# A change to a kernel

A Trainium2 kernel in raw Bass. Each change is traced through the code before it is run; then its result is given, and at the end why.

## The inputs

From the reference program:

~~~python
D_MODEL = 1024
BATCH = 1
SEQ = 256
DEPTH = 1
MIX_WIDTH = D_MODEL
CONV_CH = MIX_WIDTH // 2
RWKV_CH = MIX_WIDTH - CONV_CH
RWKV_HEAD = 64
RWKV_HEADS = RWKV_CH // RWKV_HEAD
CONV_WIDTH = 31
LORA_W = 64
LORA_A = 64
LORA_G = 128
RWKV_PROJ = 3 * RWKV_CH + LORA_W + LORA_A + LORA_G
IN_PROJ = 2 * CONV_CH + RWKV_PROJ
RWKV_SPLITS = [RWKV_CH, 2 * RWKV_CH, 3 * RWKV_CH, 3 * RWKV_CH + LORA_W, 3 * RWKV_CH + LORA_W + LORA_A]
PEER_HEADS = 8
PEER_NKEYS = 128
PEER_EXPERTS = PEER_NKEYS * PEER_NKEYS
PEER_DQ = 256
PEER_TOPK = 16
PEER_CHUNK = 128
RMS_EPS = 1e-6
LN_EPS = 1e-5
GN_EPS = 64e-5
F32 = jnp.float32
HEAD_DIM = 128
DSA_HEADS = 4
MOBA_HEADS = 4
IDX_HEADS = 8
IDX_DIM = 64
DSA_TOPK_MAX = 256
MOBA_BLOCK = 256
MOBA_TOPK = 3
D_FF = -(-8 * D_MODEL // 768) * 256
ROPE_THETA = 10000.0
EPS = 1e-6
NEG = -1e30
DSA_Q_BLOCK = 128
MOBA_Q_BLOCK = 32
DSA_W = DSA_HEADS * HEAD_DIM
MOBA_W = MOBA_HEADS * HEAD_DIM
IN_W = sum(IN_SIZES)
N_MOD = 6
def setup_inputs(seed=0):
    out = dict(first_inputs(seed))
    for name, value in second_inputs(seed + 1).items():
        if name != "x":
            out[name + "_2"] = value
    return out
def setup_inputs(seed=0):
    import zlib
    import numpy as np
    out = dict(_drawn_inputs(seed))
    spreads = {}
    factors = {'norm_mix_g': 4.509,
     'conv_dw_b': 5.268,
     'conv_ln_w': 6.759,
     'conv_ln_b': 6.914,
     'rwkv_w2': 2.905,
     'rwkv_a0': 4.147,
     'rwkv_k_k': 3.416,
     'rwkv_k_a': 3.591,
     'rwkv_gn_w': 7.424,
     'rwkv_gn_b': 7.369,
     'norm_ffn_g': 8.0,
     'g_mix_norm_2': 5.077,
     'g_ffn_norm_2': 4.07,
     'g_q_dsa_2': 8.0,
     'g_k_dsa_2': 8.0,
     'g_q_moba_2': 8.0,
     'g_k_moba_2': 8.0}
    for name, (base, spread) in spreads.items():
        noise = np.random.default_rng([zlib.crc32(name.encode()), seed]).standard_normal(out[name].shape)
        drawn = base * np.exp(spread * noise) if base else spread * noise
        out[name] = __import__('jax').numpy.asarray(drawn.astype(out[name].dtype))
    for name, factor in factors.items():
        out[name] = (out[name] * factor).astype(out[name].dtype)
    return out
~~~

## The kernel

This version passes the check below. Parts that the changes do not touch are left out, as marked.

~~~python
from contextlib import ExitStack
import numpy as np
import concourse.bass as bass
from concourse import mybir
ALU = mybir.AluOpType
ACT = mybir.ActivationFunctionType
F32 = mybir.dt.float32
U32 = mybir.dt.uint32
F32R = mybir.dt.float32r
AX_X = mybir.AxisListType.X
P = 128
D = 1024
KT = D // P
T = 256
TT = T // P
CH = 512
CT = CH // P
TAPS = 31
NPROJ = 14
C = 64
NC = T // C
HEADS, NKEYS, TOPK = 8, 128, 16
NSEL = HEADS * TOPK
# ... lines 24 to 30 left out
RING = 4
SLOT = KT * 512
GRING = 8
# ... lines 34 to 39 left out
for _name, _w in VECS:
# ... lines 41 to 46 left out
for _name, _w in CONSTS:
    CCOL[_name] = (_n, _w)
    _n += _w
# ... lines 50 to 61 stand in the diff
        o, w = CCOL[name]
        c[:, o:o + w] = a
    r = np.arange(P)[:, None] % C
# ... lines 65 to 95 left out
def build(nc, xT_in, vecs_in, consts_in, slots_in, experts_in, out):
    with ExitStack() as ctx:
        def sb(name, shape, dt=F32):
            return ctx.enter_context(nc.sbuf_tensor(name, shape, dt))
        def sem(name):
            return ctx.enter_context(nc.semaphore(name))
        psum = [ctx.enter_context(nc.psum_tensor(f"bank{i}", [P, 512], F32)) for i in range(8)]
# ... lines 103 to 105 left out
        uT = sb("uT", [P, KT, T])
        mixT = sb("mixT", [P, KT, T])
        vec = sb("vec", [P, NVEC])
        con = sb("con", [P, NCONST])
        mod1 = sb("mod1", [P, 48])
        mod2 = sb("mod2", [P, 48])
        gain = sb("gain", [P, 4, KT])
        csil = sb("csil", [P, 2, KT, 32])
        rstd = sb("rstd", [P, T])
        epsc = sb("epsc", [P, 4])
        ARENA = 28300
        arena_at = -(-nc.sbuf_base // 32) * 32
        arena = sb("arena", [P, ARENA])
# ... lines 119 to 130 left out
        def cst(name):
            o, w = CCOL[name]
            return con[:, o:o + w]
        def vcol(name, j=0, n=1):
            return vec[:, VCOL[name] + j:VCOL[name] + j + n]
        ident, ones, bones = cst("ident"), cst("ones"), cst("bones")
        slot_loaded = [sem(f"slot_loaded{i}") for i in range(RING)]
        slot_used = [sem(f"slot_used{i}") for i in range(RING)]
        def slot(n, width=512, kts=KT, rounded=False):
            return (ring_r if rounded else ring)[:, n % RING, 0:kts * width].rearrange("p (k n) -> p k n", k=kts)
        def wait_slot(eng, n):
            eng.wait_ge(slot_loaded[n % RING], 16 * (n // RING + 1))
        def free_slot(ins, n):
            ins.then_inc(slot_used[n % RING], 1)
        def load_slots(eng, first, last):
            for n in range(first, min(last, NSLOTS)):
                if n >= RING:
                    eng.wait_ge(slot_used[n % RING], n // RING)
                eng.dma_start(ring[:, n % RING, :], slots_in[n]).then_inc(slot_loaded[n % RING], 16)
        def after(name, part=None):
            o, w = SLOTS[name]
            return o + (w if part is None else part) + RING
# ... lines 153 to 161 left out
        seq_v, seq_a, seq_g = sem("seq_v"), sem("seq_a"), sem("seq_g")
        chains = {}
        def chain(key, eng, s):
            if key not in chains:
                chains[key] = Chain(eng, s)
            chains[key].eng = eng
            return chains[key]
# ... lines 169 to 189 stand in the diff
        def act_mod_row(act, q):
            act.wait_ge(gv_row, q + 1)
# ... lines 192 to 198 stand in the diff
                if q > first:
                    pe_mod_cols(pe, q - 1)
            pe_mod_cols(pe, last - 1)
        c_ready, c_zero, in_ready = sem("c_ready"), sem("c_zero"), sem("in_ready")
        with nc.Block() as block:
            @block.sync
            def _(sp):
                sp.dma_start(vec[:], vecs_in).then_inc(in_ready, 16)
                load_slots(sp, 0, 2)
                sp.dma_start(con[:], consts_in).then_inc(in_ready, 16)
                sp.dma_start(xT[:], xT_in).then_inc(in_ready, 16)
# ... lines 210 to 219 left out
            def _(pe):
                pe.wait_ge(c_ready, 2)
                pe_mod(pe, 0, 4)
# ... lines 223 to 230 left out
                v(dve.tensor_tensor(mod1[:, 0:16], psum[7][:, 0:16], vcol("ada_b", 0, 16), ALU.add))
# ... lines 232 to 282 left out
            def _(act):
                act_squares(act, lambda k: None)
            @block.tensor
            def _(pe):
                pe_sum_squares(pe)
# ... lines 288 to 328 left out
            def dve_lo(self, dve, i):
                if i < len(self.pieces):
                    dve.wait_ge(split_hi, self.base + i + 1)
                    dve.tensor_tensor(self.weights(i, True), self.weights(i), self.hi[:, i % self.buffers],
                                      ALU.subtract).then_inc(split_lo, 1)
# ... lines 334 to 354 left out
        LEAD = 3
# ... lines 356 to 361 left out
        win = Split([(SLOTS["w_in"][0] + s, 512, col, i) for i, (s, col) in enumerate(w_in_tiles[:SPLIT])],
                    KT, uT, 10496, in_mm)
        with nc.Block() as block:
            @block.sync
            def _(sp):
                load_slots(sp, after("ada"), after("ada2"))
            @block.gpsimd
            def _(pool):
                pool.memset(pB[:, :, 0:1], 0.0).then_inc(in_zero, 1)
                pool.memset(ypad[:, :, 0:TAPS - 1], 0.0).then_inc(in_zero, 1)
# ... lines 372 to 457 left out
        B0 = 8960
# ... lines 459 to 474 left out
        with nc.Block() as block:
            @block.sync
            def _(sp):
                load_slots(sp, after("ada2"), after("ada3"))
# ... lines 479 to 578 left out
            def _(pe):
                n = SLOTS["lora"][0]
                wait_slot(pe, n)
                lora = ring[:, n % RING, :]
                pe.wait_ge(rw["th"], 1)
                pe.wait_ge(rw["sg"], 1)
                def col(ct):
# ... lines 586 to 622 left out
        def bdm(at):
            return area(at, CT, P)
        names = ["Po", "Q", "QT", "N", "RB", "RK", "tb", "tk"]
        mat = {n: bdm(i * 512) for i, n in enumerate(names)}
        RP, WM = ([area(4608 + (2 * j + i) * 1024, CT, 2, P) for j in range(2)] for i in range(2))
        Ss = area(4096, CT, C)
        Vs = area(4352, CT, C)
        Us = area(B0 + 18448, CT, C)
        Rn = area(B0 + 18704, CT, C)
        st = area(B0 + 18960, 3, NC, CT)
        yT = T0
        Ybd = uT[:, :, :].rearrange("p a (d x) -> p (a d) x", d=2).rearrange("p (c e) x -> p c e x", c=NC)
        yn = area(B0 + 17424, NC, CT, C)
        sq = area(512, NC, CT, C)
        rc_mm, rc_ev, rc_zero, rc_half, rc_sum, rc_var, rc_sd = (sem(f"rc_{x}") for x in ("mm", "ev", "zero", "half", "sum", "var", "sd"))
        def two(bank, n=P):
            return psum[bank][:, 0:2 * n].rearrange("p (c x) -> p c x", c=2)
        class Steps:
            (G1, G3, G2, TV, P2, M2, TB, TK, L1R, L1W, L2R, L2W, L3R, L3W, RN, Q_, QT_, Z_, Q2T, Y_, U_, S_,
             Y) = range(23)
            COUNT = 2 * 23
        S = Steps
        NEEDS = {S.P2: S.G3, S.M2: S.G3, S.L1R: S.M2, S.L1W: S.M2, S.L2R: S.L1W, S.L2W: S.L1W, S.L3R: S.L2W,
# ... lines 646 to 648 left out
        with nc.Block() as block:
            @block.gpsimd
            def _(pool):
# ... lines 652 to 656 left out
                for a in (RP[0][:, :, 0, :], WM[0][:, :, 0, :], RP[1][:, :, 1, :], WM[1][:, :, 1, :]):
                    g(pool.memset(a[0:64, :, C:P], 0.0))
# ... lines 659 to 675 stand in the diff
                            for j in range(2):
                                for i, (l, r_) in enumerate(terms):
# ... lines 678 to 714 left out
                    products(S.Y_, [(m("Po"), part(RP[0], 0))])
                    products(S.U_, [(part(RP[1], 0), lambda ct: Rn[:, ct, :])], C)
# ... lines 717 to 730 stand in the diff
                for c in range(NC):
# ... lines 732 to 738 stand in the diff
                        s = H[head]
                        return dve.tensor_tensor(dst[s, tiles(h), head * C:head * C + C], two(bank, width)[s, :, off:off + C],
                                                 cst(mask)[s].unsqueeze(1).to_broadcast([64, 2, C]), ALU.mult)
                    def last(ins):
                        ins.then_inc(rc_ev, 1)
                    def copy(k, dst):
                        for h in HALVES:
                            last(dve.tensor_copy(dst[:, tiles(h)], two(begin(k, h))))
# ... lines 747 to 811 left out
                bc = [P, NC * CT, C]
# ... lines 813 to 827 left out
                for c in range(NC):
                    dve.wait_ge(rc_mm, NC * S.COUNT + c + 1)
# ... lines 830 to 833 left out
                dve.wait_ge(rc_ev, NC * (S.COUNT + 2))
                for ct in range(CT):
                    v(dve.tensor_scalar(yT[:, ct, :], yT[:, ct, :], vcol("rwkv_gn_w", ct), vcol("rwkv_gn_b", ct),
# ... lines 837 to 848 stand in the diff
                           squares=True):
            mm, ev = sem(tag + "_mm"), sem(tag + "_ev")
            s0 = SLOTS[name][0]
            sp3 = Split([(s0 + s, width, col, i) for i, (s, col) in enumerate(tiles)], kts, rhs, at, mm, buffers,
                        x_split)
            with nc.Block() as block:
                @block.sync
                def _(sp):
                    load_slots(sp, *load)
                @block.tensor
                def _(pe):
                    for i in range(len(tiles)):
                        sp3.pe_products(pe, i, psum[i][:, 0:T], wait_x=not x_split).then_inc(mm, 1)
# ... lines 862 to 864 left out
                def _(act):
# ... lines 866 to 870 left out
                    for i in range(len(tiles)):
                        sp3.act_hi(act, i + LEAD)
                        if squares:
                            act.wait_ge(ev, i + 1)
                            act.activation(uT[:, i, :], xT[:, i, :], ACT.Square).then_inc(nm_sq, 1)
                @block.vector
                def _(dve):
# ... lines 878 to 882 left out
                    for i, (s, _) in enumerate(tiles):
                        sp3.dve_lo(dve, i + LEAD)
                        dve.wait_ge(mm, i + 1)
                        dve.scalar_tensor_tensor(xT[:, i, :], psum[i][:, 0:T], gates[:, i:i + 1], xT[:, i, :],
                                                 ALU.mult, ALU.add).then_inc(ev, 1)
# ... lines 888 to 978 stand in the diff
                            if op is not ops[0]:
                                dve.wait_ge(tk_ready, count[0] - n + 1)
                            op(j).then_inc(tk_ready, 1)
                            count[0] += 1
                    dve.wait_ge(tk_ready, count[0])
                def top16(src, wrk, vals, inds, n):
                    lanes([lambda j: dve.max(vals(j)[:, 0:8], src(j)),
                           lambda j: dve.max_index(inds(j)[:, 0:8], vals(j)[:, 0:8], src(j)),
# ... lines 987 to 1131 stand in the diff
                for tt in range(TT):
                    for h in range(2):
                        act.copy(ptok[:, tt, 512 * h:512 * h + 512], psum[2 * tt + h][:, :]).then_inc(px_ev, 1)
                act_squares(act, lambda k: act.wait_ge(px_out, k + 1))
            @block.tensor
            def _(pe):
                pe.wait_ge(px_ev, 2 * TT)
# ... lines 1139 to 1147 left out
            def _(dve):
                for k in range(KT):
                    dve.wait_ge(px_mm, k // 2 + 1)
                    dve.scalar_tensor_tensor(xT[:, k, :], psum[4 + k // 2][:, (k % 2) * T:(k % 2 + 1) * T],
                                             mod1[:, 40 + k:41 + k], xT[:, k, :], ALU.mult, ALU.add).then_inc(px_out, 1)
# ... lines 1153 to 1156 left out
            def _(act):
                act.wait_ge(nm_ms, norms[0] + 1)
                inverse_root(act, rstd[:], psum[0][:, 0:T], 1.0 / D, epsc[:, 0:1], nm_rstd,
                             2 * norms[0] + 1).then_inc(nm_rstd, 1)
                act_squares(act, lambda k: act.wait_ge(nm_n, KT * norms[0] + k + 1))
            @block.vector
            def _(dve):
                dve.wait_ge(nm_rstd, 2 * norms[0] + 2)
                for k in range(KT):
                    dve.scalar_tensor_tensor(xT[:, k, :], xT[:, k, :], vcol("final_g", k), rstd[:],
                                             ALU.mult, ALU.mult).then_inc(nm_n, 1)
            @block.tensor
            def _(pe):
                norms[0] += 1
                pe_sum_squares(pe)
# ... lines 1172 to 1179 left out
        def item(kind, s, col, dst, func=ACT.Copy, scale=1.0):
# ... lines 1181 to 1191 left out
        i2_mm, i2_ev = sem("i2_mm"), sem("i2_ev")
        i2_feat = [n for n, it in enumerate(items) if it[0] == "feat"]
        wi2 = Split([(SLOTS["w_in2"][0] + items[n][1], 512, items[n][2], n) for n in i2_feat], KT, uT, 11552, i2_mm)
# ... lines 1195 to 1201 stand in the diff
                for n, (kind, s, col, *_) in enumerate(items):
                    if n == 0 or items[n - 1][1] != s:
                        wait_slot(pe, s0 + s)
# ... lines 1205 to 1207 left out
                    if kind == "feat":
                        wi2.pe_products(pe, i2_feat.index(n), bank[:, 0:T]).then_inc(i2_mm, 1)
# ... lines 1210 to 1221 left out
            def _(act):
                s0 = SLOTS["w_in2"][0]
# ... lines 1224 to 1233 left out
            def _(dve):
                mix2_norm.dve(dve, wi2)
                for i in range(LEAD, len(i2_feat)):
                    wi2.dve_lo(dve, i)
# ... lines 1238 to 1261 left out
                    act.sem_inc(slot_used[(SLOTS["gates"][0] + n // 4) % RING], 1)
# ... lines 1263 to 1397 left out
        at = {x: sem("at_" + x) for x in ("s", "sm", "max", "exp", "rec", "p", "t", "pT", "o", "oT")}
# ... lines 1399 to 1403 left out
            def _(sp):
                load_slots(sp, after("w_in2"), after("gates"))
# ... lines 1406 to 1486 left out
            def _(sp):
                load_slots(sp, after("gates"), after("w_br"))
            @block.tensor
            def _(pe):
                for n in range(16):
                    if n >= 8:
                        pe.wait_ge(br_ev, n - 7)
                    wbr.pe_products(pe, n, psum[n % 8][:, 0:T], 4 * (n // 8)).then_inc(br_mm, 1)
            @block.scalar
            def _(act):
                wbr.act_start(act)
                for n in range(LEAD, 16):
                    wbr.act_hi(act, n)
# ... lines 1500 to 1528 left out
            def _(sp):
                load_slots(sp, after("w_out2"), after("w_gu"))
# ... lines 1531 to 1578 left out
        out_done = sem("out_done")
        with nc.Block() as block:
            @block.sync
            def _(sp):
                sp.dma_start(out, xT[:]).then_inc(out_done, 16)
                sp.wait_ge(out_done, 16)
STOP = None
def kernel(**inputs):
    import concourse.bacc as bacc
    from concourse.bass_utils import run_bass_kernel_spmd
    w = {k: np.asarray(v) for k, v in inputs.items()}
# ... lines 1590 to 1596 stand in the diff
    def fill(name, a, width=512):
        s0, n = SLOTS[name]
# ... lines 1599 to 1605 left out
    tiles(SLOTS["w_in"][0] + 5, np.concatenate([wi, np.zeros((D, 256), np.float32)], axis=1))
    s = SLOTS["lora"][0]
    slots[s, 0:64, 0:CH] = w["rwkv_w2"][0]
    slots[s, 64:128, 0:CH] = w["rwkv_a2"][0]
    slots[s, :, CH:2 * CH] = w["rwkv_g2"][0]
# ... lines 1611 to 1617 stand in the diff
        tiles(s + j, wi[:, j * 512:(j + 1) * 512])
    tiles(s + 4, np.concatenate([wi[:, 2048:2120], np.zeros((D, 440), np.float32)], axis=1))
# ... lines 1620 to 1632 left out
    experts = np.concatenate([w["peer_u"][0], w["peer_v"][0]], axis=1)
# ... lines 1634 to 1643 left out
~~~

## The check

Each version is built for the chip and then run in the instruction-level simulator with its race detector on. The run must end, and the outputs must be finite and agree with the reference within bounds. A version can fail by a data race, a semaphore race, a deadlock, NaN or inf, wrong values, a read of memory that it has not written, or a refusal by the build. The simulator fills memory that was never written with NaN and refuses most reads of bytes that still belong to an earlier tile. The race detector takes semaphore waits and drains, with what follows from them, as order. Queue order serves between TensorE's matmuls and transposes, except in the row-tile case below; on another engine it does not order a compute instruction's write after an earlier compute instruction's read, whatever the distance. It also counts as data races, when nothing orders them, two engines on one PSUM bank and 32-partition quadrant, reads included; two matmuls from different row tiles of one tiling mode into one bank and quadrant; and two Pool instructions in which different Q7 cores both read or both write the same 16 partitions, the cores being counted from each operand's start partition. A wait on an engine's compute instruction covers its earlier compute instructions. Most reads of SBUF or PSUM bytes last written under another tensor's name are refused, padding included.

## Change 1, to the kernel above

~~~diff
--- before.py
+++ after.py
@@ -50,12 +50,13 @@
 NCONST = _n
 SLOTS = {}
 _n = 0
-for _name, _w in [("ada", 4), ("w_in", 6), ("ada2", 2), ("lora", 1), ("ada3", 6), ("w_out", 2), ("w_q", 4),
-                  ("keys", 1), ("mod2", 12),
+for _name, _w in [("ada", 4), ("w_in", 6), ("ada2", 2), ("lora", 1), ("ada3", 6), ("mod2", 12), ("w_out", 2),
+                  ("w_q", 4),
                   ("w_in2", 10), ("rope", 1), ("gates", 2), ("w_br", 2), ("w_out2", 2), ("w_gu", 11), ("w_down", 8)]:
     SLOTS[_name] = (_n, _w)
     _n += _w
 NSLOTS = _n
+KEYS_AT = NSLOTS
 def shape_constants():
     c = np.zeros((P, NCONST), np.float32)
     def put(name, a):
@@ -169,21 +170,26 @@
         GV = [(0, SLOTS[n][0] + i) for n in ("ada", "ada2", "ada3") for i in range(SLOTS[n][1])]
         GV += [(1, SLOTS["mod2"][0] + i) for i in range(12)]
         gv_row, gv_out, gv_col = sem("gv_row"), sem("gv_out"), sem("gv_col")
+        mod1_read = sem("mod1_read")
         mrow = area(ARENA - 512, 512)
+        def row_bank(q):
+            return 6 if 12 <= q < 18 else 5 + q % 2
         def pe_mod_row(pe, q):
             which, n = GV[q]
             wait_slot(pe, n)
-            if q >= 2:
+            if 13 <= q < 18:
+                pe.wait_ge(gv_out, q)
+            elif q >= 2:
                 pe.wait_ge(gv_out, q - 1)
             for k in range(KT):
                 g = 32 * (k % 4)
-                ins = pe.matmul(psum[5 + q % 2][g:g + 32, :], csil[:, which, k, :], slot(n)[:, k, :],
+                ins = pe.matmul(psum[row_bank(q)][g:g + 32, :], csil[:, which, k, :], slot(n)[:, k, :],
                                 start=(k < 4), stop=(k >= 4))
             ins.then_inc(gv_row, 1)
         def pe_mod_cols(pe, q):
             pe.wait_ge(gv_out, q + 1)
             for m in range(4):
-                col = 4 * (q % 12) + m
+                col = 4 * q + m
                 ins = pe.matmul(psum[7][:, col:col + 1], mrow[:, m * P:(m + 1) * P], ones[:, 0:1],
                                 start=True, stop=True)
             ins.then_inc(gv_col, 1)
@@ -192,7 +198,7 @@
             act.sem_inc(slot_used[GV[q][1] % RING], 1)
             if q:
                 act.wait_ge(gv_col, q)
-            act.copy(mrow, psum[5 + q % 2][:, :]).then_inc(gv_out, 1)
+            act.copy(mrow, psum[row_bank(q)][:, :]).then_inc(gv_out, 1)
         def pe_mod(pe, first, last):
             for q in range(first, last):
                 pe_mod_row(pe, q)
@@ -659,17 +665,26 @@
                     g(pool.memset(a[64:128, :, 0:C], 0.0))
                 g(pool.memset(Ybd, 0.0))
                 pool.memset(Ss, 0.0).then_inc(rc_zero, 1)
+            @block.sync
+            def _(sp):
+                load_slots(sp, after("ada3"), after("mod2"))
             @block.tensor
             def _(pe):
+                pe_mod_row(pe, 12)
+                pe.wait_ge(mod1_read, 1)
+                pe_mod_row(pe, 13)
+                pe_mod_cols(pe, 12)
+                pe_mod_row(pe, 14)
+                pe_mod_cols(pe, 13)
                 pe.wait_ge(rc_zero, 1)
                 for c in range(NC):
                     base = c * S.COUNT
                     def begin(k, h):
                         n = base + 2 * k + h
-                        need = max(n - 6, base + 2 * NEEDS[k] + h + 1 if k in NEEDS else 0, 0)
+                        need = max(n - 5, base + 2 * NEEDS[k] + h + 1 if k in NEEDS else 0, 0)
                         if need > 0:
                             pe.wait_ge(rc_ev, need)
-                        return n % 7
+                        return n % 6
                     def products(k, terms, n=P):
                         for h in HALVES:
                             b = begin(k, h)
@@ -717,14 +732,32 @@
                     products(S.S_, [(m("tb"), lambda ct: Us[:, ct, :]), (m("tk"), lambda ct: Vs[:, ct, :])], C)
                     products(S.Y, [(bd(BDr), lambda ct: Ss[:, ct, :]), (m("RB"), lambda ct: Us[:, ct, :]),
                                    (m("RK"), lambda ct: Vs[:, ct, :])], C)
+                    pe_mod_cols(pe, 14 + c)
+                    if c < NC - 1:
+                        pe_mod_row(pe, 15 + c)
+                pe.wait_ge(rc_ev, NC * S.COUNT)
+                pe_mod_row(pe, 18)
+                pe_mod_row(pe, 19)
+                pe_mod_cols(pe, 18)
+                pe_mod_row(pe, 20)
                 for c in range(NC):
                     pe.wait_ge(rc_ev, NC * S.COUNT + c + 1)
                     for ct in range(CT):
                         ins = pe.transpose(psum[c][:, ct * P:(ct + 1) * P], Ybd[:, c, ct, :], ident)
                     ins.then_inc(rc_mm, 1)
+                for q in (21, 22, 23):
+                    pe_mod_cols(pe, q - 2)
+                    pe_mod_row(pe, q)
+                pe_mod_cols(pe, 22)
+                pe_mod_cols(pe, 23)
             @block.vector
             def _(dve):
                 v = chain("v", dve, seq_v)
+                dve.wait_ge(gv_col, 12)
+                dve.tensor_tensor(mod1[:, 16:48], psum[7][:, 16:48], vcol("ada_b", 16, 32),
+                                  ALU.add).then_inc(mod1_read, 1)
+                dve.wait_ge(mod1_read, 1)
+                v(dve.scalar_tensor_tensor(gain[:, 1, :], mod1[:, 32:40], 1.0, vcol("norm_ffn_g", 0, 8), ALU.add, ALU.mult))
                 dve.wait_ge(rc_zero, 1)
                 halves = [0]
                 H = (slice(0, 64), slice(64, 128))
@@ -732,7 +765,7 @@
                     base = c * S.COUNT
                     def begin(k, h):
                         dve.wait_ge(rc_mm, base + 2 * k + h + 1)
-                        return (base + 2 * k + h) % 7
+                        return (base + 2 * k + h) % 6
                     def tiles(h):
                         return slice(2 * h, 2 * h + 2)
                     def masked(dst, bank, h, head, mask, width=P, off=0):
@@ -837,12 +870,14 @@
                                         ALU.mult, ALU.add))
                 v(dve.tensor_tensor(yT, yT, bv, ALU.add))
                 v(dve.tensor_tensor(mixT[:, 4:8, :], yT, gate, ALU.mult))
-                v(dve.tensor_tensor(mod1[:, 16:48], psum[7][:, 16:48], vcol("ada_b", 16, 32), ALU.add))
-                v(dve.scalar_tensor_tensor(gain[:, 1, :], mod1[:, 32:40], 1.0, vcol("norm_ffn_g", 0, 8), ALU.add, ALU.mult))
             @block.scalar
             def _(act):
+                for q in range(12, 19):
+                    act_mod_row(act, q)
                 act.wait_ge(rc_var, 1)
                 act.activation(st[:, 2], st[:, 1], ACT.Sqrt).then_inc(rc_sd, 1)
+                for q in range(19, 24):
+                    act_mod_row(act, q)
         if STOP == "rwkv":
             return
         def residual_block(tag, name, tiles, rhs, gates, load, at, width=512, kts=KT, buffers=6, x_split=None,
@@ -888,91 +923,151 @@
                         if i == len(tiles) - 1 or tiles[i + 1][0] != s:
                             dve.sem_inc(slot_used[(s0 + s) % RING], 1)
         eight = [(i // 4, (i % 4) * P) for i in range(8)]
-        residual_block("o1", "w_out", eight, mixT, mod1[:, 16:24], (after("ada3"), after("w_out")), 0)
+        residual_block("o1", "w_out", eight, mixT, mod1[:, 16:24], (after("mod2"), after("w_out")), 0)
         if STOP == "w_out":
             return
         ffn_norm = Norm(gain[:, 1, :], mod1[:, 24:32])
         NHP = 2 * HEADS
-        qT = area(0, NHP, T)
-        utok = area(4096, TT, D)
-        wq_mm, wq_ev, ut_mm = sem("wq_mm"), sem("wq_ev"), sem("ut_mm")
-        wq = Split([(SLOTS["w_q"][0] + i // 4, 512, (i % 4) * P, i) for i in range(NHP)], KT, uT, 6144, wq_mm)
+        NROW = TT * NSEL
+        DIAGS = 4
+        utok = area(0, TT, D)
+        qT = area(9216, 4, T)
+        prob = area(10240, TT, NSEL)
+        expert = area(10496, TT, NSEL).bitcast(U32)
+        hdot = area(10752, NROW)
+        hgel = area(11008, NROW)
+        diag = area(11264, DIAGS, P)
+        ROWS_AT = ARENA - GRING * 2 * D
+        rows = area(ROWS_AT, GRING, 2 * D)
+        assert ROWS_AT >= 11264 + DIAGS * P
+        ptok = area(0, TT, D)
+        keys = mixT[:, :, :].rearrange("p a (b k) -> p (a b) k", k=NKEYS)
+        temps = uT[:, :, :].rearrange("p a t -> p (a t)")
+        def temp(at, *shape):
+            n = int(np.prod(shape))
+            names = "abcd"[:len(shape)]
+            return temps[:, at:at + n].rearrange(f"p ({' '.join(names)}) -> p {' '.join(names)}",
+                                                 **{k: x for k, x in zip(names[1:], shape[1:])})
+        top, topi, topu = temp(0, TT, 2, TOPK), temp(64, TT, 2, TOPK), temp(128, TT, 2, TOPK).bitcast(U32)
+        work = temp(192, 2 * TT, NKEYS)
+        cand, cwork = temp(704, TT, TOPK * TOPK), temp(1216, TT, TOPK * TOPK)
+        hot = temp(1216, TT, TOPK, TOPK)
+        best, posu = temp(1728, TT, TOPK), temp(1760, TT, TOPK).bitcast(U32)
+        half_u, half_f = temp(1792, TT, TOPK).bitcast(U32), temp(1824, TT, TOPK)
+        pick = temp(1856, 2, TT, TOPK)
+        den = temp(1920, TT, 1)
+        wq_mm, wq_ev, ut_mm, ut_ev = sem("wq_mm"), sem("wq_ev"), sem("ut_mm"), sem("ut_ev")
+        keys_loaded, mod2_read = sem("keys_loaded"), sem("mod2_read")
+        sc_mm, sc_used, tk_ready, tk_best, tk_exp, tk_expert = (
+            sem(x) for x in ("sc_mm", "sc_used", "tk_ready", "tk_best", "tk_exp", "tk_expert"))
+        row_loaded = [sem(f"row_loaded{j}") for j in range(GRING)]
+        rows_used, dotted, gelued, diag_ready = (sem(x) for x in ("rows_used", "dotted", "gelued", "diag_ready"))
+        px_ev, px_mm, px_out = sem("px_ev"), sem("px_mm"), sem("px_out")
+        wq = Split([(SLOTS["w_q"][0] + i // 4, 512, (i % 4) * P, i) for i in range(NHP)], KT, uT, 2048, wq_mm,
+                   buffers=3)
+        def row_of(h, tt, k):
+            return (h * TT + tt) * TOPK + k
+        def picked(a, h):
+            return a[:, :, h * TOPK:(h + 1) * TOPK]
         with nc.Block() as block:
             @block.sync
             def _(sp):
-                load_slots(sp, after("w_out"), after("w_q"))
+                sp.dma_start(mixT[:, :, :].rearrange("p a t -> p (a t)"), slots_in[KEYS_AT][:, 0:NHP * NKEYS]
+                             ).then_inc(keys_loaded, 16)
+                load_slots(sp, after("w_out"), SLOTS["w_in2"][0])
+                sp.wait_ge(rows_used, NROW - GRING)
+                load_slots(sp, SLOTS["w_in2"][0], after("w_q"))
+            @block.gpsimd
+            def _(pool):
+                for h in range(HEADS):
+                    pool.wait_ge(tk_expert, h + 1)
+                    for tt in range(TT):
+                        for k in range(TOPK):
+                            r = row_of(h, tt, k)
+                            if r >= GRING:
+                                pool.wait_ge(rows_used, r - GRING + 1)
+                            at = h * TOPK + k
+                            pool.indirect_dma_start(rows[:, r % GRING, :], None, experts_in,
+                                                    bass.IndirectOffsetOnAxis(ap=expert[:, tt, at:at + 1], axis=0)
+                                                    ).then_inc(row_loaded[r % GRING], 16)
             @block.tensor
             def _(pe):
-                wq.pe_products(pe, 0, psum[0][:, 0:T]).then_inc(wq_mm, 1)
+                def piece(i):
+                    if i >= 2:
+                        pe.wait_ge(wq_ev, i - 1)
+                    wq.pe_products(pe, i, psum[4 + i % 2][:, 0:T]).then_inc(wq_mm, 1)
+                def scores(h):
+                    pe.wait_ge(wq_ev, 2 * h + 2)
+                    if h == 0:
+                        pe.wait_ge(keys_loaded, 16)
+                    if h == 1:
+                        pe.wait_ge(mod2_read, 1)
+                    if h >= 2:
+                        pe.wait_ge(sc_used, h - 1)
+                    for tt in range(TT):
+                        for p in range(2):
+                            ins = pe.matmul(psum[6 + h % 2][:, (2 * tt + p) * NKEYS:(2 * tt + p + 1) * NKEYS],
+                                            qT[:, (2 * h + p) % 4, tt * P:(tt + 1) * P], keys[:, 2 * h + p, :],
+                                            start=True, stop=True)
+                    ins.then_inc(sc_mm, 1)
+                piece(0)
+                piece(1)
                 for tt in range(TT):
                     for h in range(2):
                         for j in range(4):
-                            ins = pe.transpose(psum[4 + 2 * tt + h][:, j * P:(j + 1) * P],
+                            ins = pe.transpose(psum[2 * tt + h][:, j * P:(j + 1) * P],
                                                uT[:, 4 * h + j, tt * P:(tt + 1) * P], ident)
                         ins.then_inc(ut_mm, 1)
-                for i in range(1, NHP):
-                    if i >= 4:
-                        pe.wait_ge(wq_ev, i - 3)
-                    wq.pe_products(pe, i, psum[i % 4][:, 0:T]).then_inc(wq_mm, 1)
-            @block.vector
-            def _(dve):
-                ffn_norm.dve(dve, wq)
-                for i in range(LEAD, NHP):
-                    wq.dve_lo(dve, i)
+                scores(0)
+                for h in range(1, HEADS):
+                    piece(2 * h)
+                    piece(2 * h + 1)
+                    scores(h)
+                pe.wait_ge(ut_ev, 2 * TT)
+                for h in range(HEADS):
+                    for tt in range(TT):
+                        for k in range(TOPK):
+                            r = row_of(h, tt, k)
+                            pe.wait_ge(diag_ready, r + 1)
+                            for half in range(2):
+                                ins = pe.matmul(psum[2 * tt + half][:, :], diag[:, r % DIAGS, :],
+                                                rows[:, r % GRING, D + 512 * half:D + 512 * half + 512],
+                                                start=(h == 0 and k == 0), stop=(h == HEADS - 1 and k == TOPK - 1))
+                            ins.then_inc(rows_used, 1)
             @block.scalar
             def _(act):
+                def best_exp(h):
+                    act.wait_ge(tk_best, h + 1)
+                    act.activation(picked(prob, h), picked(prob, h), ACT.Exp).then_inc(tk_exp, 1)
                 ffn_norm.act(act, wq)
-                for tt in range(TT):
-                    for h in range(2):
-                        act.wait_ge(ut_mm, 2 * tt + h + 1)
-                        act.copy(utok[:, tt, 512 * h:512 * h + 512], psum[4 + 2 * tt + h][:, :])
                 s0 = SLOTS["w_q"][0]
                 for i in range(NHP):
                     wq.act_hi(act, i + LEAD)
                     act.wait_ge(wq_mm, i + 1)
                     if i % 4 == 3:
                         act.sem_inc(slot_used[(s0 + i // 4) % RING], 1)
-                    act.copy(qT[:, i, :], psum[i % 4][:, 0:T]).then_inc(wq_ev, 1)
-        top = area(6144, TT, NHP, TOPK)
-        topi = area(6656, TT, NHP, TOPK)
-        topu = area(7168, TT, NHP, TOPK).bitcast(U32)
-        work = area(7680, 8, P)
-        keys = area(17000, NHP, NKEYS)
-        cand = area(8704, HEADS, TOPK * TOPK)
-        cwork = area(10752, HEADS, TOPK * TOPK)
-        best = area(12800, TT, HEADS, TOPK)
-        posu = area(13056, TT, HEADS, TOPK).bitcast(U32)
-        half_u = area(13312, HEADS, TOPK).bitcast(U32)
-        half_f = area(13440, HEADS, TOPK)
-        pick = area(13568, 2, HEADS, TOPK)
-        hot = area(13824, HEADS, TOPK, TOPK)
-        prob = area(15872, TT, HEADS, TOPK)
-        expert = area(16128, TT, NSEL).bitcast(U32)
-        den = area(16384, TT, HEADS)
-        best0 = area(16400, TT, HEADS, TOPK)
-        keys_out, sc_mm, sc_used, tk_ready, tk_best, tk_exp = (sem(x) for x in ("keys_out", "sc_mm", "sc_used", "tk_ready", "tk_best", "tk_exp"))
-        with nc.Block() as block:
-            @block.sync
-            def _(sp):
-                load_slots(sp, after("w_q"), after("mod2"))
-            @block.tensor
-            def _(pe):
-                pe.wait_ge(keys_out, 1)
-                for g in range(2 * CT):
-                    if g >= 5:
-                        pe.wait_ge(sc_used, g - 4)
-                    tt = g // 4
-                    for j in range(4):
-                        hp = 4 * (g % 4) + j
-                        ins = pe.matmul(psum[g % 5][:, j * P:(j + 1) * P], qT[:, hp, tt * P:(tt + 1) * P],
-                                        keys[:, hp, :], start=True, stop=True)
-                    ins.then_inc(sc_mm, 1)
-                    if g in (4, 7):
-                        pe_mod(pe, *((12, 14) if g == 4 else (14, 24)))
+                    if i >= 4:
+                        act.wait_ge(sc_mm, (i - 4) // 2 + 1)
+                    act.copy(qT[:, i % 4, :], psum[4 + i % 2][:, 0:T]).then_inc(wq_ev, 1)
+                    if i == 1:
+                        for n in range(2 * TT):
+                            act.wait_ge(ut_mm, n + 1)
+                            act.copy(utok[:, n // 2, 512 * (n % 2):512 * (n % 2) + 512], psum[n][:, :]).then_inc(ut_ev, 1)
+                    if i == 9:
+                        best_exp(0)
+                for h in range(HEADS):
+                    for tt in range(TT):
+                        for k in range(TOPK):
+                            r = row_of(h, tt, k)
+                            act.wait_ge(dotted, r + 1)
+                            act.activation(hgel[:, r:r + 1], hdot[:, r:r + 1], ACT.Gelu).then_inc(gelued, 1)
+                            if tt == 1 and k == 3 and h < HEADS - 1:
+                                best_exp(h + 1)
             @block.vector
             def _(dve):
                 v = chain("v", dve, seq_v)
                 count = [0]
+                bc = [P, TT, TOPK, TOPK]
                 def lanes(ops, n):
                     for op in ops:
                         for j in range(n):
@@ -987,145 +1082,89 @@
                            lambda j: dve.match_replace(wrk(j), vals(j)[:, 0:8], src(j), TAKEN),
                            lambda j: dve.max(vals(j)[:, 8:16], wrk(j)),
                            lambda j: dve.max_index(inds(j)[:, 8:16], vals(j)[:, 8:16], wrk(j))], n)
-                for tt in range(TT):
-                    for g in range(4):
-                        dve.wait_ge(sc_mm, 4 * tt + g + 1)
-                        top16(lambda j: psum[(4 * tt + g) % 5][:, j * P:(j + 1) * P], lambda j: work[:, j, :],
-                              lambda j: top[:, tt, 4 * g + j, :], lambda j: topu[:, tt, 4 * g + j, :], 4)
-                        dve.sem_inc(sc_used, 1)
-                    v(dve.tensor_copy(topi[:, tt], topu[:, tt]))
-                    bc = [P, HEADS, TOPK, TOPK]
-                    v(dve.tensor_tensor(cand.rearrange("p h (a b) -> p h a b", a=TOPK),
-                                        top[:, tt, 0::2, :].unsqueeze(3).to_broadcast(bc),
-                                        top[:, tt, 1::2, :].unsqueeze(2).to_broadcast(bc), ALU.add))
-                    top16(lambda j: cand[:, j, :], lambda j: cwork[:, j, :], lambda j: best[:, tt, j, :],
-                          lambda j: posu[:, tt, j, :], HEADS)
-                    dve.tensor_tensor(best0[:, tt], best[:, tt], best[:, tt, :, 0:1].to_broadcast([P, HEADS, TOPK]),
+                def key_top(h):
+                    dve.wait_ge(sc_mm, h + 1)
+                    top16(lambda j: psum[6 + h % 2][:, j * NKEYS:(j + 1) * NKEYS], lambda j: work[:, j, :],
+                          lambda j: top[:, j // 2, j % 2, :], lambda j: topu[:, j // 2, j % 2, :], 2 * TT)
+                    dve.sem_inc(sc_used, 1)
+                    v(dve.tensor_copy(topi, topu))
+                    v(dve.tensor_tensor(cand.rearrange("p t (a b) -> p t a b", a=TOPK),
+                                        top[:, :, 0, :].unsqueeze(3).to_broadcast(bc),
+                                        top[:, :, 1, :].unsqueeze(2).to_broadcast(bc), ALU.add))
+                def cand_top(h):
+                    top16(lambda j: cand[:, j, :], lambda j: cwork[:, j, :], lambda j: best[:, j, :],
+                          lambda j: posu[:, j, :], TT)
+                    dve.tensor_tensor(picked(prob, h), best, best[:, :, 0:1].to_broadcast([P, TT, TOPK]),
                                       ALU.subtract).then_inc(tk_best, 1)
-                    for half, (op, by) in enumerate(((ALU.logical_shift_right, 4), (ALU.bitwise_and, 15))):
-                        v(dve.tensor_scalar(half_u, posu[:, tt], by, None, op))
-                        v(dve.tensor_copy(half_f, half_u))
-                        v(dve.tensor_tensor(hot, half_f.unsqueeze(3).to_broadcast(bc),
-                                            cst("iota").unsqueeze(1).unsqueeze(1).to_broadcast(bc), ALU.is_equal))
-                        v(dve.tensor_tensor(hot, hot, topi[:, tt, half::2, :].unsqueeze(2).to_broadcast(bc), ALU.mult))
-                        v(dve.tensor_reduce(pick[:, half], hot, AX_X, ALU.add))
+                def decode(h, half):
+                    op, by = ((ALU.logical_shift_right, 4), (ALU.bitwise_and, 15))[half]
+                    v(dve.tensor_scalar(half_u, posu, by, None, op))
+                    v(dve.tensor_copy(half_f, half_u))
+                    v(dve.tensor_tensor(hot, half_f.unsqueeze(3).to_broadcast(bc),
+                                        cst("iota").unsqueeze(1).unsqueeze(1).to_broadcast(bc), ALU.is_equal))
+                    v(dve.tensor_tensor(hot, hot, topi[:, :, half, :].unsqueeze(2).to_broadcast(bc), ALU.mult))
+                    v(dve.tensor_reduce(pick[:, half], hot, AX_X, ALU.add))
+                def experts(h):
                     v(dve.scalar_tensor_tensor(pick[:, 0], pick[:, 0], float(NKEYS), pick[:, 1], ALU.mult, ALU.add))
-                    v(dve.tensor_copy(expert[:, tt].rearrange("p (h k) -> p h k", h=HEADS), pick[:, 0]))
-                    dve.wait_ge(tk_exp, tt + 1)
-                    v(dve.tensor_reduce(den[:, tt], prob[:, tt], AX_X, ALU.add))
-                    v(dve.reciprocal(den[:, tt], den[:, tt]))
-                    v(dve.tensor_tensor(prob[:, tt], prob[:, tt], den[:, tt].unsqueeze(2).to_broadcast([P, HEADS, TOPK]),
-                                        ALU.mult))
+                    dve.tensor_copy(picked(expert, h), pick[:, 0]).then_inc(tk_expert, 1)
+                def gates(h):
+                    dve.wait_ge(tk_exp, h + 1)
+                    v(dve.tensor_reduce(den[:, :, 0], picked(prob, h), AX_X, ALU.add))
+                    v(dve.reciprocal(den[:, :, 0], den[:, :, 0]))
+                    v(dve.tensor_tensor(picked(prob, h), picked(prob, h), den.to_broadcast([P, TT, TOPK]), ALU.mult))
+                def make_diag(h, tt, k):
+                    r, at = row_of(h, tt, k), h * TOPK + k
+                    dve.wait_ge(gelued, r + 1)
+                    if r >= DIAGS:
+                        dve.wait_ge(rows_used, r - DIAGS + 1)
+                    dve.tensor_scalar(diag[:, r % DIAGS, :], ident, hgel[:, r:r + 1], prob[:, tt, at:at + 1],
+                                      ALU.mult, ALU.mult).then_inc(diag_ready, 1)
                 dve.wait_ge(gv_col, 24)
-                v(dve.tensor_tensor(mod2[:, 0:48], psum[7][:, 0:48], vcol("b_mod_2", 0, 48), ALU.add))
+                dve.tensor_tensor(mod2[:, 0:48], psum[7][:, 48:96], vcol("b_mod_2", 0, 48),
+                                  ALU.add).then_inc(mod2_read, 1)
+                dve.wait_ge(mod2_read, 1)
                 v(dve.scalar_tensor_tensor(gain[:, 2, :], mod2[:, 8:16], 1.0, vcol("g_mix_norm_2", 0, 8), ALU.add, ALU.mult))
                 v(dve.scalar_tensor_tensor(gain[:, 3, :], mod2[:, 32:40], 1.0, vcol("g_ffn_norm_2", 0, 8), ALU.add, ALU.mult))
-            @block.scalar
-            def _(act):
-                n = SLOTS["keys"][0]
-                wait_slot(act, n)
-                act.copy(keys, slot(n, NKEYS, NHP)).then_inc(keys_out, 1)
-                act.wait_ge(keys_out, 1)
-                act.sem_inc(slot_used[n % RING], 1)
-                for q in range(12, 24):
-                    if q == 16:
-                        act.wait_ge(tk_best, 1)
-                        act.activation(prob[:, 0], best0[:, 0], ACT.Exp).then_inc(tk_exp, 1)
-                    act_mod_row(act, q)
-                act.wait_ge(tk_best, 2)
-                act.activation(prob[:, 1], best0[:, 1], ACT.Exp).then_inc(tk_exp, 1)
-        if STOP == "topk":
-            return
-        HALF = GRING
-        BODY = 2 * HALF
-        DIAGS = 4
-        rows = area(10752, GRING, 2 * D)
-        ROWS_AT = 10752
-        prob2 = area(0, TT, NSEL)
-        expert2 = area(256, TT, NSEL).bitcast(U32)
-        stage = area(512, 2, HALF).bitcast(U32)
-        pstage = area(528, BODY)
-        hdot = area(544, BODY)
-        hgel = area(560, BODY)
-        zrow = area(576, 512)
-        diag = area(1088, DIAGS, P)
-        dump = area(1600, D)
-        ptok = area(6144, TT, D)
-        assert ROWS_AT + GRING * 2 * D <= ARENA and ROWS_AT >= 6144 + TT * D
-        pe_copied = sem("pe_copied")
-        row_loaded = [sem(f"row_loaded{j}") for j in range(GRING)]
-        staged, pstaged, rows_used, dotted, gelued, diag_ready, z_ready, turn = (
-            sem(x) for x in ("staged", "pstaged", "rows_used", "dotted", "gelued", "diag_ready", "z_ready", "turn"))
-        px_ev, px_mm, px_out = sem("px_ev"), sem("px_mm"), sem("px_out")
-        with nc.Block() as block:
-            @block.vector
-            def _(dve):
-                dve.tensor_copy(prob2, prob.rearrange("p t h k -> p t (h k)"))
-                dve.tensor_copy(expert2, expert)
-        LOOPS = NSEL // BODY
-        with nc.Block() as block:
-            @block.gpsimd
-            def _(pool):
-                for tt in range(TT):
-                    with pool.Fori(0, LOOPS) as i:
-                        for half in range(2):
-                            k = 2 * (tt * LOOPS) + half
-                            pool.wait_ge(rows_used, i * BODY + (tt * NSEL + half * HALF + 1))
-                            pool.tensor_copy(stage[:, half, :], expert2[:, tt, bass.ds(i * BODY + half * HALF, HALF)]
-                                             ).then_inc(staged, 1)
-                            pool.wait_ge(staged, i * 2 + (k + 1))
-                            pool.sem_inc(turn, 1)
-                            for j in range(HALF):
-                                pool.wait_ge(rows_used, i * BODY + (tt * NSEL + half * HALF + j + 1))
-                                pool.sem_inc(turn, 1)
-                                pool.indirect_dma_start(rows[:, j, :], None, experts_in,
-                                                        bass.IndirectOffsetOnAxis(ap=stage[:, half, j:j + 1], axis=0)
-                                                        ).then_inc(row_loaded[j], 16)
-            @block.vector
-            def _(dve):
-                v = chain("v", dve, seq_v)
-                dve.memset(zrow, 0.0).then_inc(z_ready, 1)
-                dve.sem_inc(diag_ready, 1)
-                def make_diag(tt, i, q):
-                    dve.wait_ge(gelued, i * BODY + (tt * NSEL + q + 1))
-                    dve.wait_ge(rows_used, i * BODY + (tt * NSEL + q + GRING - DIAGS + 1))
-                    dve.tensor_scalar(diag[:, q % DIAGS, :], ident, hgel[:, q:q + 1], pstage[:, q:q + 1],
-                                      ALU.mult, ALU.mult).then_inc(diag_ready, 1)
-                for tt in range(TT):
-                    with dve.Fori(0, LOOPS) as i:
-                        dve.wait_ge(diag_ready, i * BODY + (tt * NSEL + 1))
-                        dve.tensor_copy(pstage, prob2[:, tt, bass.ds(i * BODY, BODY)]).then_inc(pstaged, 1)
-                        dve.wait_ge(pstaged, i + (tt * LOOPS + 1))
-                        for q in range(BODY):
-                            dve.wait_ge(row_loaded[q % GRING], i * 32 + (tt * LOOPS * 32 + 16 * (q // GRING + 1)))
-                            dve.tensor_tensor_reduce(dump, rows[:, q % GRING, 0:D], utok[:, tt, :], 1.0, 0.0,
-                                                     ALU.mult, ALU.add, hdot[:, q:q + 1]).then_inc(dotted, 1)
-                            if q:
-                                make_diag(tt, i, q - 1)
-                            dve.wait_ge(dotted, i * BODY + (tt * NSEL + q + 1))
-                        make_diag(tt, i, BODY - 1)
-            @block.scalar
-            def _(act):
-                for tt in range(TT):
-                    with act.Fori(0, LOOPS) as i:
-                        for q in range(BODY):
-                            act.wait_ge(dotted, i * BODY + (tt * NSEL + q + 1))
-                            act.activation(hgel[:, q:q + 1], hdot[:, q:q + 1], ACT.Gelu).then_inc(gelued, 1)
-            @block.tensor
-            def _(pe):
-                pe.wait_ge(z_ready, 1)
-                for b in range(2 * TT):
-                    pe.matmul(psum[b][:, :], ident, zrow, start=True, stop=False, skip_group_check=True)
-                pe.sem_inc(rows_used, GRING)
-                for tt in range(TT):
-                    with pe.Fori(0, LOOPS) as i:
-                        for q in range(BODY):
-                            pe.wait_ge(diag_ready, i * BODY + (tt * NSEL + q + 2))
-                            for h in range(2):
-                                ins = pe.matmul(psum[2 * tt + h][:, :], diag[:, q % DIAGS, :],
-                                                rows[:, q % GRING, D + 512 * h:D + 512 * h + 512],
-                                                start=False, stop=False, skip_group_check=True)
-                            ins.then_inc(rows_used, 1)
+                ffn_norm.dve(dve, wq)
+                wq.dve_lo(dve, 3)
+                wq.dve_lo(dve, 4)
+                dve.wait_ge(ut_mm, 2 * TT)
+                key_top(0)
+                wq.dve_lo(dve, 5)
+                cand_top(0)
+                wq.dve_lo(dve, 6)
+                decode(0, 0)
+                wq.dve_lo(dve, 7)
+                decode(0, 1)
+                experts(0)
+                for i in range(8, NHP):
+                    wq.dve_lo(dve, i)
+                gates(0)
+                before = None
+                for h in range(HEADS):
+                    for tt in range(TT):
+                        for k in range(TOPK):
+                            r = row_of(h, tt, k)
+                            dve.wait_ge(row_loaded[r % GRING], 16 * (r // GRING + 1))
+                            dve.tensor_tensor_reduce(rows[:, r % GRING, 0:D], rows[:, r % GRING, 0:D], utok[:, tt, :],
+                                                     1.0, 0.0, ALU.mult, ALU.add, hdot[:, r:r + 1]).then_inc(dotted, 1)
+                            if before:
+                                make_diag(*before)
+                            before = (h, tt, k)
+                            if h == HEADS - 1:
+                                continue
+                            if (tt, k) == (0, 2):
+                                key_top(h + 1)
+                            if (tt, k) == (0, 6):
+                                cand_top(h + 1)
+                            if (tt, k) == (0, 9):
+                                decode(h + 1, 0)
+                            if (tt, k) == (0, 12):
+                                decode(h + 1, 1)
+                                experts(h + 1)
+                            if (tt, k) == (1, 10):
+                                gates(h + 1)
+                make_diag(*before)
         with nc.Block() as block:
             @block.scalar
             def _(act):
@@ -1195,7 +1234,7 @@
         with nc.Block() as block:
             @block.sync
             def _(sp):
-                load_slots(sp, after("mod2"), after("w_in2"))
+                load_slots(sp, after("w_q"), after("w_in2"))
             @block.tensor
             def _(pe):
                 s0 = SLOTS["w_in2"][0]
@@ -1590,7 +1629,7 @@
     def cols(a):
         return np.asarray(a).reshape(-1, P).T
     vecs = np.ascontiguousarray(np.concatenate([cols(w[name]) for name, _ in VECS], axis=1))
-    slots = np.zeros((NSLOTS, P, SLOT), np.float32)
+    slots = np.zeros((NSLOTS + 1, P, SLOT), np.float32)
     def tiles(n, a):
         k = a.shape[0] // P
         slots[n, :, 0:k * a.shape[1]] = a.reshape(k, P, -1).transpose(1, 0, 2).reshape(P, -1)
@@ -1611,7 +1650,7 @@
     fill("mod2", w["w_mod_2"][0])
     fill("w_out", w["w_out"][0])
     fill("w_q", w["peer_w_q"][0])
-    slots[SLOTS["keys"][0], :, 0:2048] = w["peer_sub_keys"][0].reshape(16, NKEYS, P).transpose(2, 0, 1).reshape(P, -1)
+    slots[KEYS_AT, :, 0:2048] = w["peer_sub_keys"][0].reshape(16, NKEYS, P).transpose(2, 0, 1).reshape(P, -1)
     wi = w["w_in_2"][0]
     s = SLOTS["w_in2"][0]
     for j in range(4):
~~~

### Trace

1. The hunks, in order.
   - SLOTS: mod2 moves before w_out, keys leaves the ring, and `KEYS_AT = NSLOTS`.
   - Row helpers: `row_bank`, new gv_out waits, columns `4 * q + m` in psum[7], and the new semaphore mod1_read.
   - `act_mod_row` copies from `row_bank(q)` into mrow.
   - RWKV block: sync loads are added. PE runs rows 12 to 23, the recurrence uses banks modulo 6, DVE reads mod1 at the start, and ACT runs rows 12 to 23.
   - w_out: new load range.
   - PEER: one block replaces three, with keys in mixT, temps in uT, new arena areas, Pool gathers, and mod2 read from psum[7][:, 48:96].
   - w_in2 load range and host slots array.

2. Slots. The table is now ada 0-3, w_in 4-9, ada2 10-11, lora 12, ada3 13-18, mod2 19-30, w_out 31-32, w_q 33-36, w_in2 37-46. `after` adds RING = 4. The RWKV block loads 23 to 34, and w_out loads 35 and 36. In PEER the first range is 37 to 37, which is empty; the second loads 37 to 40 after `rows_used` reaches 248. The w_in2 block loads 41 to 50. Slot 34 needs slot 30 used, which is row 23, and ACT frees it in the RWKV block. Every range meets the next one.

3. Row banks and their waits. Row 11 used bank 6 and row 12 uses bank 6 again, while row 12 waits only for gv_out 11. Can it overwrite row 11 before the copy? `pe_mod` ends with `pe_mod_cols(pe, last - 1)`, which waits for gv_out 12 on PE for q = 11. The blocks that run rows 4 to 11 are left out, but DVE here waits for gv_col 12, which needs the same column step. Rows 13 to 17 wait for gv_out q, so the previous copy out of bank 6 is finished. Row 18 goes to bank 5 after `rc_ev` reaches NC * COUNT. The recurrence has moved to banks 0 to 5, and its wait is `n - 5`: step n reuses the bank of step n-6, evacuated at count n-5. Right.

4. Do the row chains deadlock? ACT runs q = 12 to 18 and then waits for rc_var. PE runs rows 18 and 19, cols 18 (gv_out 19, which ACT gives before rc_var), row 20 (gv_out 19), then the transposes. None of these needs a copy after 18. ACT then does row 19, and PE's cols 19 waits for gv_out 20. The chain advances.

5. Bank 7 and mod1. DVE waits for gv_col 12 and reads psum[7][:, 16:48], then increments mod1_read. PE waits for mod1_read before row 13 and cols 12, the first new write in bank 7. Ordered.

6. Where does mrow lie, now that it is written inside the RWKV block? `mrow = area(ARENA - 512, 512)` with ARENA = 28300, so it covers words 27788 to 28299. The RWKV areas in the same arena, with `B0 = 8960`, are:
   - `Us = area(B0 + 18448, CT, C)`: 27408 to 27663 (4 x 64 = 256 words).
   - `Rn = area(B0 + 18704, CT, C)`: 27664 to 27919.
   - `st = area(B0 + 18960, 3, NC, CT)`: 27920 to 27967 (48 words).
   
   So mrow shares words 27788 to 27919 with Rn and all 48 words of st. Before the change no row copy was made in this block: rows 12 to 23 belonged to the later top-k block, so the overlap was harmless there.

7. Does something order the two uses? Take c = 0. PE issues row 14, cols 13, then waits for rc_zero and starts the recurrence. ACT's copy of q = 14, `act.copy(mrow, psum[row_bank(q)][:, :])`, waits for gv_row 15 and gv_col 14, and can then run at any time. The printed PE code next waits for that copy at `pe_mod_cols(pe, 14 + c)`, after all the products of c = 0. Within c = 0, Rn feeds `products(S.U_, [(part(RP[1], 0), lambda ct: Rn[:, ct, :])], C)`, so it is produced before U_ in that trip, from the PE results of step RN. The exact line that fills Rn is in a left-out stretch. Whichever engine fills it, the PE read of Rn at U_ is printed: it reads words 27664 to 27919, while ACT's mrow write covers 27788 to 27919.

8. Could PE's own waits order that read after ACT's copy? `begin` waits only on rc_ev, which the recurrence's evacuations increment. gv_out is waited for in rows and cols only: before the recurrence of c = 0 the last such waits are gv_out 14 (row 14 and cols 13), not 15. In the other direction, ACT's copy of q = 14 waits for gv_row 15, issued before the recurrence, so it does not follow the U_ read either. The pair is unordered both ways. The Trainium skill's overview states that engines run in parallel with separate instruction streams and meet only through semaphores, and calls unsynchronised access to the same memory a real hazard.

9. A middle trip: after c = 0 PE issues cols 14 and row 15. ACT copies q = 15 after gv_col 15, while PE goes on to U_ of c = 1 with no gv_out 16 wait until cols 15 at the trip's end. The same pair recurs, and likewise for q = 16 and 17.

10. The end shows the fault once more. ACT writes `st[:, 2]` with Sqrt from `st[:, 1]`, increments rc_sd, and then starts copies 19 to 23 straight onto st. The next consumer of the deviations on DVE is in left-out lines, but nothing printed holds row 19's copy for it: it waits only for gv_row 20 and gv_col 19. ACT's own Sqrt reads `st[:, 1]` and its row-19 copy writes there too.

11. The remaining places, briefly. psum[7][:, 48:96] holds the mod2 columns from the RWKV block until PEER's DVE reads them. Between the two, `residual_block("o1", ...)` runs eight tiles with `psum[i][:, 0:T]`. Tile i = 7 writes psum[7][:, 0:256], which covers columns 48 to 95. So mod2 becomes w_out products plus bias: a second fault, finite and ordered, giving wrong values later.

12. PEER space: diag ends at 11264 + 512 = 11776, and ROWS_AT = 28300 - 16384 = 11916, so the assertion holds. Split pieces start at 2048, and the utok copies share that ground under 2048 only. Keys arrive in mixT under that name before `keys_loaded` 16. Scores(1) on bank 7 waits for mod2_read.

13. Weighing. The mrow overlap is met first, during the recurrence, and lacks an ordering semaphore on every schedule; the detector works from semaphore order, so it should report SBUF accesses by ACT against PE (or the engine that fills Rn). The clobbered mod2 columns come a block later. The forecast is a failure by a data race in the arena at words 27788 to 27919.

Verdict before the run: it fails with a data race (chance of passing: 3 in 100).

### Result

The version failed with a data race.

~~~text
RaceCondition: Single-core race (core 0)
WRITE(arena) without proper synchronization with prior op WRITE(arena) which is Activation instruction #101, but this WRITE is only synchronized with Activation instructions through #100.
Prior Instruction I-2970 : ACT TensorCopy wait:S[gv_col]>=14 out=[dt.float32@arena_set+27788:[[28300, 128], [1, 512]]] in=[dt.float32@bank6_set:[[512, 128], [1, 512]]]  update:S[gv_out]++1
Current Instruction I-2450 : DVE TensorScalarPtr wait:S[rc_mm]>=29 out=[dt.float32@arena_set+27664:[[28300, 128], [1, 128]]] in=[dt.float32@bank4_set:[[512, 128], [1, 128]], -1] op0=AluOpType.mult reverse0=False op1=AluOpType.bypass reverse1=False apply_transpose=False is_tensor_scalar_addr=False is_scalar_tensor_tensor=False is_tensor_tensor_scan=False negate_second_output=False  update:S[rc_ev]++1
~~~

## Trying a fix

Steps 6 to 8 found it: prior I-2970 is ACT's row-14 copy to word 27788, current I-2450 is DVE's Rn write at 27664 after rc_mm 29. Step 11's clobbered mod2 columns are mended too. So is an untraced deadlock: scores(3) needs key_top(1), held behind wq pieces 8 to 15.

~~~diff
--- before.py
+++ after.py
@@ -31,5 +31,5 @@
 RING = 4
 SLOT = KT * 512
-GRING = 8
+GRING = 6
 VECS = [("ada_b", 48), ("norm_mix_g", 8), ("conv_dw_w", TAPS * CT), ("conv_dw_b", CT), ("conv_ln_w", CT),
         ("conv_ln_b", CT), ("rwkv_mu", NPROJ), ("rwkv_w0", CT), ("rwkv_a0", CT), ("rwkv_k_k", CT),
@@ -175,4 +175,6 @@
         def row_bank(q):
             return 6 if 12 <= q < 18 else 5 + q % 2
+        def row_half(q, h):
+            return rstd[:, 0:256] if h == 0 and q >= 12 else mrow[:, 256 * h:256 * h + 256]
         def pe_mod_row(pe, q):
             which, n = GV[q]
@@ -191,5 +193,6 @@
             for m in range(4):
                 col = 4 * q + m
-                ins = pe.matmul(psum[7][:, col:col + 1], mrow[:, m * P:(m + 1) * P], ones[:, 0:1],
+                ins = pe.matmul(psum[7][:, col:col + 1],
+                                row_half(q, m // 2)[:, (m % 2) * P:(m % 2 + 1) * P], ones[:, 0:1],
                                 start=True, stop=True)
             ins.then_inc(gv_col, 1)
@@ -199,5 +202,6 @@
             if q:
                 act.wait_ge(gv_col, q)
-            act.copy(mrow, psum[row_bank(q)][:, :]).then_inc(gv_out, 1)
+            act.copy(row_half(q, 0), psum[row_bank(q)][:, 0:256])
+            act.copy(row_half(q, 1), psum[row_bank(q)][:, 256:512]).then_inc(gv_out, 1)
         def pe_mod(pe, first, last):
             for q in range(first, last):
@@ -871,4 +875,8 @@
                 v(dve.tensor_tensor(yT, yT, bv, ALU.add))
                 v(dve.tensor_tensor(mixT[:, 4:8, :], yT, gate, ALU.mult))
+                dve.wait_ge(gv_col, 24)
+                v(dve.tensor_tensor(mod2[:, 0:48], psum[7][:, 48:96], vcol("b_mod_2", 0, 48), ALU.add))
+                v(dve.scalar_tensor_tensor(gain[:, 2, :], mod2[:, 8:16], 1.0, vcol("g_mix_norm_2", 0, 8), ALU.add, ALU.mult))
+                v(dve.scalar_tensor_tensor(gain[:, 3, :], mod2[:, 32:40], 1.0, vcol("g_ffn_norm_2", 0, 8), ALU.add, ALU.mult))
             @block.scalar
             def _(act):
@@ -932,5 +940,5 @@
         DIAGS = 4
         utok = area(0, TT, D)
-        qT = area(9216, 4, T)
+        qT = area(11776, NHP, T)
         prob = area(10240, TT, NSEL)
         expert = area(10496, TT, NSEL).bitcast(U32)
@@ -940,5 +948,5 @@
         ROWS_AT = ARENA - GRING * 2 * D
         rows = area(ROWS_AT, GRING, 2 * D)
-        assert ROWS_AT >= 11264 + DIAGS * P
+        assert ROWS_AT >= 11776 + NHP * T
         ptok = area(0, TT, D)
         keys = mixT[:, :, :].rearrange("p a (b k) -> p (a b) k", k=NKEYS)
@@ -958,5 +966,5 @@
         den = temp(1920, TT, 1)
         wq_mm, wq_ev, ut_mm, ut_ev = sem("wq_mm"), sem("wq_ev"), sem("ut_mm"), sem("ut_ev")
-        keys_loaded, mod2_read = sem("keys_loaded"), sem("mod2_read")
+        keys_loaded = sem("keys_loaded")
         sc_mm, sc_used, tk_ready, tk_best, tk_exp, tk_expert = (
             sem(x) for x in ("sc_mm", "sc_used", "tk_ready", "tk_best", "tk_exp", "tk_expert"))
@@ -1001,6 +1009,4 @@
                     if h == 0:
                         pe.wait_ge(keys_loaded, 16)
-                    if h == 1:
-                        pe.wait_ge(mod2_read, 1)
                     if h >= 2:
                         pe.wait_ge(sc_used, h - 1)
@@ -1008,5 +1014,5 @@
                         for p in range(2):
                             ins = pe.matmul(psum[6 + h % 2][:, (2 * tt + p) * NKEYS:(2 * tt + p + 1) * NKEYS],
-                                            qT[:, (2 * h + p) % 4, tt * P:(tt + 1) * P], keys[:, 2 * h + p, :],
+                                            qT[:, 2 * h + p, tt * P:(tt + 1) * P], keys[:, 2 * h + p, :],
                                             start=True, stop=True)
                     ins.then_inc(sc_mm, 1)
@@ -1023,5 +1029,6 @@
                     piece(2 * h)
                     piece(2 * h + 1)
-                    scores(h)
+                    if h < 3:
+                        scores(h)
                 pe.wait_ge(ut_ev, 2 * TT)
                 for h in range(HEADS):
@@ -1029,4 +1036,6 @@
                         for k in range(TOPK):
                             r = row_of(h, tt, k)
+                            if (tt, k) == (1, 0) and h + 3 < HEADS:
+                                scores(h + 3)
                             pe.wait_ge(diag_ready, r + 1)
                             for half in range(2):
@@ -1047,7 +1056,5 @@
                     if i % 4 == 3:
                         act.sem_inc(slot_used[(s0 + i // 4) % RING], 1)
-                    if i >= 4:
-                        act.wait_ge(sc_mm, (i - 4) // 2 + 1)
-                    act.copy(qT[:, i % 4, :], psum[4 + i % 2][:, 0:T]).then_inc(wq_ev, 1)
+                    act.copy(qT[:, i, :], psum[4 + i % 2][:, 0:T]).then_inc(wq_ev, 1)
                     if i == 1:
                         for n in range(2 * TT):
@@ -1120,10 +1127,4 @@
                     dve.tensor_scalar(diag[:, r % DIAGS, :], ident, hgel[:, r:r + 1], prob[:, tt, at:at + 1],
                                       ALU.mult, ALU.mult).then_inc(diag_ready, 1)
-                dve.wait_ge(gv_col, 24)
-                dve.tensor_tensor(mod2[:, 0:48], psum[7][:, 48:96], vcol("b_mod_2", 0, 48),
-                                  ALU.add).then_inc(mod2_read, 1)
-                dve.wait_ge(mod2_read, 1)
-                v(dve.scalar_tensor_tensor(gain[:, 2, :], mod2[:, 8:16], 1.0, vcol("g_mix_norm_2", 0, 8), ALU.add, ALU.mult))
-                v(dve.scalar_tensor_tensor(gain[:, 3, :], mod2[:, 32:40], 1.0, vcol("g_ffn_norm_2", 0, 8), ALU.add, ALU.mult))
                 ffn_norm.dve(dve, wq)
                 wq.dve_lo(dve, 3)
~~~

From row 12 the copies use rstd and words 28044 to 28299, above st's end at 27968. DVE reads mod2 before w_out overwrites bank 7. All sixteen pieces finish before the row loop; scores(h + 3) follows key_top(h + 1). With six row buffers, qT ends at 15872, below ROWS_AT 16012. The risk is a left-out use of rstd or GRING, or Split storage past 9216; the long PEER block has not yet been simulated. Chance of passing: 68 in 100.

The patched version passed the check.

The run confirms the patched version as a whole, which was not run on a chip. From row 12 on, no row copy touches Rn or st, so the patch cures the reported fault and adds no order between them. The bank 7 and deadlock hunks were not tested alone. It gives up two of eight row buffers. Feeding pieces 8 to 15 into the row loop on PE, ACT and DVE could perhaps keep eight; that was not tried.

## Why change 1 failed

The check's own rule decides the case: only semaphore waits and drains, with what follows from them, count as order between engines, and two writes to the same words need it. DVE's write waits for `rc_mm` 29, which PE reaches without a wait for `gv_out` 15, so nothing puts that write after ACT's row-14 copy.

Before the change `mrow` overlapped Rn and st too, but rows 12 to 23 ran in the later top-k block, so no row copy fell inside the recurrence.

A chip would be exposed to corruption: the Trainium skill's overview page says engines run in parallel and that unsynced access to the same memory is a real hazard. Not run.

The trace in hindsight. Steps 6 to 8 decided it. Step 1 is false in "one block replaces three": four `with nc.Block()` blocks (w_q, top-k, the prob2 copy, the row loop) become one. Step 7 left open which engine fills Rn because that line is left out; the message settles it as DVE, at step RN. Step 10's st overlap follows from printed lines, but what DVE does with st is left out, and no race on st was reported. Step 11's second fault, w_out's tile 7 writing psum[7] columns 0 to 255 over the mod2 columns 48 to 95, was not shown by a run; the patched version does not have it, since it reads them at the end of the RWKV block after `dve.wait_ge(gv_col, 24)`. Step 4 asked about deadlock for the row chains alone, and step 12 checked PEER's space and named two of its waits, but did not follow the waits of each engine to the end. Step 12 is also wrong that the utok copies share ground with the Split pieces: utok ends at word 2047 and the pieces start at 2048. The deadlock at scores(3) that the try names follows from the printed lines, but the race ended the run before it could show.

To carry over. When work that uses a scratch area is moved into another block, compare its word range with every buffer live in that block. For each overlapping pair of accesses of which at least one writes, look for an order made by semaphore waits or drains. Look on one engine too: outside TensorE, queue order does not put a compute instruction's write after an earlier compute instruction's read. Where several blocks become one, also follow each engine's waits in its own program order to the end.
